# A change to a kernel

A Trainium2 kernel in Tile for eight cores. Each change is traced through the code before it is run; then its result is given, and at the end why.

## The inputs

From the reference program:

~~~python
D_MODEL = 1024
BATCH = 1
SEQ = 1024
DEPTH = 2
DIFF_HEADS = 4
DIFF_QK_DIM = 32
DIFF_V_DIM = 2 * DIFF_QK_DIM
ATTN_BLOCK = 128
DIL_HEADS = 6
DIL_HEAD_DIM = 64
DIL_PATTERNS = ((128, 1), (512, 4), (2048, 16))
DIL_BLOCK = 128
SSD_HEADS = 6
SSD_HEAD_DIM = 64
SSD_GROUPS = 2
SSD_HEADS_PER_GROUP = SSD_HEADS // SSD_GROUPS
SSD_STATE = 128
SSD_CONV = 4
SSD_CHUNK = 128
SSD_INNER = SSD_HEADS * SSD_HEAD_DIM
SSD_XBC = SSD_INNER + 2 * SSD_GROUPS * SSD_STATE
DIFF_WIDTH = DIFF_HEADS * DIFF_V_DIM
DIL_WIDTH = DIL_HEADS * DIL_HEAD_DIM
MIX_WIDTH = DIFF_WIDTH + DIL_WIDTH + SSD_INNER
IN_SIZES = (DIFF_HEADS * 2 * DIFF_QK_DIM, DIFF_HEADS * 2 * DIFF_QK_DIM, DIFF_WIDTH,
            DIL_WIDTH, DIL_WIDTH, DIL_WIDTH,
            SSD_INNER, SSD_XBC, SSD_HEADS)
IN_WIDTH = sum(IN_SIZES)
IN_OFFSETS = tuple(sum(IN_SIZES[:i + 1]) for i in range(len(IN_SIZES) - 1))
D_FF = 2816
FFN_CONV = 3
ROPE_THETA = 10000.0
NORM_EPS = 1e-6
~~~

The reference program's inputs, by name, type and shape, before any split over the cores:

~~~text
x: bfloat16 [1, 1024, 1024]
pre_mix_norm: bfloat16 [2, 1024]
w_in: bfloat16 [2, 1024, 3206]
diff_lambda: bfloat16 [2, 4, 32]
diff_head_norm: bfloat16 [2, 64]
ssd_conv_w: bfloat16 [2, 4, 896]
ssd_conv_b: bfloat16 [2, 896]
ssd_dt_bias: bfloat16 [2, 6]
ssd_A_log: bfloat16 [2, 6]
ssd_D: bfloat16 [2, 6]
ssd_norm: bfloat16 [2, 384]
w_out: bfloat16 [2, 1024, 1024]
post_mix_norm: bfloat16 [2, 1024]
pre_ffn_norm: bfloat16 [2, 1024]
ffn_up: bfloat16 [2, 1024, 5632]
ffn_conv_w: bfloat16 [2, 3, 5632]
ffn_conv_b: bfloat16 [2, 5632]
ffn_down: bfloat16 [2, 2816, 1024]
post_ffn_norm: bfloat16 [2, 1024]
~~~

## The kernel

This version passes the check below. Parts that the changes do not touch are left out, as marked.

~~~python
import math
from contextlib import ExitStack
import numpy as np
import ml_dtypes
import concourse.bass as bass
from concourse import mybir
BF = mybir.dt.bfloat16
HF = mybir.dt.float16
F32 = mybir.dt.float32
A = mybir.AluOpType
F = mybir.ActivationFunctionType
X = mybir.AxisListType.X
PSUM = bass.MemoryType.PSUM
GROUPS = [list(range(8))]
D = 1024
S = 1024
DFF = 2816
FC = 352
FT = (128, 128, 96)
NEG = -1.0e30
EPS = 1e-6
bf16 = ml_dtypes.bfloat16
DBG = None
def input_shard_spec():
    return {"x": (None, ("core_a", "core_b", "hbm"), None)}
def _tables():
# ... lines 27 to 31 left out
    for t in range(2):
# ... lines 33 to 43 left out
        perm[t, r ^ half, r] = 1.0
    def mult(dist, t):
        if t == 0:
            return (dist >= 0).astype(np.int64)
        c = ((dist <= 128).astype(np.int64) + ((dist % 4 == 0) & (dist <= 512)) + ((dist % 16 == 0) & (dist <= 2048)))
        return np.where(dist >= 0, c, 0)
# ... lines 50 to 56 left out
    fsq = np.stack([(r[:, None] <= r[None, :]), (r[:, None] > r[None, :]), np.ones((128, 128))], axis=1)
# ... lines 58 to 68 left out
def kernel(tc, ins, outs):
    nc = tc.nc
    T = {k: nc.inline_tensor(v, name=f"const_{k}") for k, v in _tables().items()}
    pid = nc.sync.partition_id()
    typ = nc.sync.snap(pid // 4)
    SYNC = mybir.DependencyInfo(mybir.DependencyClass.Sync, mybir.DependencyReason.DATA)
    NOSYNC = mybir.DependencyInfo(mybir.DependencyClass.NoSync, mybir.DependencyReason.DATA)
    def dbg(name, ap):
        if DBG is not None:
            DBG(tc, name, ap)
    def after(inst, *prev, info=SYNC):
        for p_ in prev:
            tc.add_manual_dep(inst.ins, p_.ins.name, info, reason="order")
    class Tables:
        cur = None
        load = None
        used = []
    def table(name):
        i = nc.scalar.preload_act_table_set(name)
        after(i, *Tables.used, info=NOSYNC)
        if Tables.load is not None:
            after(i, Tables.load, info=NOSYNC)
        Tables.load, Tables.used = i, []
    def act(out, in_, func, **kw):
        i = nc.scalar.activation(out, in_, func, **kw)
        if func in (F.Exp, F.Ln, F.Silu):
            after(i, Tables.load, info=NOSYNC)
            Tables.used.append(i)
        return i
    EXPSET, SILUSET = "natural_log_exp_and_others", "silu_and_others"
    with ExitStack() as es:
        cp = es.enter_context(tc.tile_pool(name="cp", bufs=1))
        wp = es.enter_context(tc.tile_pool(name="wp", bufs=1))
        hpool = es.enter_context(tc.tile_pool(name="hp", bufs=1))
        sp = es.enter_context(tc.tile_pool(name="sp", bufs=2))
        pb = es.enter_context(tc.tile_pool(name="pb", bufs=3, space=PSUM))
        ps = es.enter_context(tc.tile_pool(name="ps", bufs=2, space=PSUM))
        def big(shape=(128, 1024), dt=F32):
            return pb.tile(list(shape), dt, tag="big", name="big")
        def small(shape, dt=F32):
            return ps.tile(list(shape), dt, tag="sm", name="sm")
        def lnexp(ss, n, cols, tag):
            ln = sp.tile([128, cols], F32, name=f"ln_{tag}")
            act(ln[:], ss, F.Ln, bias=eps[:], scale=1.0 / n)
            rs = sp.tile([128, cols], F32, name=f"rs_{tag}")
            act(rs[:], ln[:], F.Exp, scale=-0.5)
            return rs
        xin = cp.tile([128, D], BF, name="xin")
        nc.sync.dma_start(out=xin[:], in_=ins["x"][0])
        grow = cp.tile([128, 128], BF, name="grow")
        nc.vector.memset(grow[:], 0.0)
        eye = cp.tile([128, 128], HF, name="eye")
        nc.scalar.dma_start(out=eye[:], in_=T["eye"][:])
        ident = eye[:]
        sq = cp.tile([128, 2, 128], BF, name="sq")
        nc.scalar.dma_start(out=sq[:], in_=T["sq"][:])
        causT, identb = (sq[:, i, :] for i in range(2))
        crow = cp.tile([128, 128], BF, name="crow")
        nc.vector.memset(crow[:], 0.0)
# ... lines 128 to 130 left out
        eps = cp.tile([128, 1], F32, name="eps")
        nc.vector.memset(eps[:], EPS)
        one = cp.tile([128, 1], F32, name="one")
# ... lines 134 to 137 left out
        gT = cp.tile([128, 32], F32, name="gT")
        nc.vector.tensor_copy(gT[:], gpt[:])
        W = [dict(), dict()]
        def load_qkv(l, which, *gate):
            if "qkv" not in W[l]:
                W[l]["qkv"] = wp.tile([128, 8, 3, 2, 64], BF, name="wqkv")
            w = W[l]["qkv"]
            src = ins["w_in"][l]
            for i, (d0, e0, e1) in enumerate(((0, 256, 64), (256, 384, 64), (512, 512, 64))):
                if i not in which:
                    continue
                offa = nc.sync.snap(pid * 64 + d0 + typ * (e0 + pid * e1))
                offb = nc.sync.snap(offa + typ * 64)
                for q, o in enumerate((offa, offb)):
                    after(nc.sync.dma_start(out=w[:, :, i, q, :], in_=src[:, bass.ds(o, 64)].rearrange("(k p) c -> p k c", p=128)), *gate)
        def load_ssd(l, *gate):
            w = wp.tile([128, 8, 1286], BF, name="wssd")
            for h in range(2):
                after(nc.sync.dma_start(out=w[:, 4 * h:4 * h + 4, :], in_=ins["w_in"][l, 512 * h:512 * h + 512, 1920:3206].rearrange("(k p) c -> p k c", p=128)), *gate)
            W[l]["ssd"] = w
        def load_out(l, *gate):
            w = wp.tile([128, 8, 1024], BF, name="wout")
            for h in range(2):
                after(nc.sync.dma_start(out=w[:, 4 * h:4 * h + 4, :], in_=ins["w_out"][l, 512 * h:512 * h + 512].rearrange("(k p) c -> p k c", p=128)), *gate)
            W[l]["out"] = w
        def load_up(l, *gate):
            w = wp.tile([128, 8, 2, FC], BF, name="wup")
            for gv in range(2):
                o = nc.sync.snap(pid * FC + gv * DFF)
                after(nc.sync.dma_start(out=w[:, :, gv, :], in_=ins["ffn_up"][l][:, bass.ds(o, FC)].rearrange("(k p) c -> p k c", p=128)), *gate)
            W[l]["up"] = w
        def load_down(l, fp, *gate):
            w = fp.tile([128, 8, 3, 1024], BF, name="wdown")
            for j in range(3):
                n = FT[j]
                after(nc.sync.dma_start(out=w[:n, :, j, :], in_=ins["ffn_down"][l].rearrange("(r c) d -> c r d", r=8)[j * 128:j * 128 + n]), *gate)
            W[l]["down"] = w
        load_qkv(0, (0, 1))
        x = cp.tile([128, D], F32, name="x")
        xb = cp.tile([128, D], BF, name="xin")
        def sumsq(src_halves, tag):
            ss = sp.tile([128, 2], F32, name=f"ss_{tag}")
            for h, s_ in enumerate(src_halves):
                jk = sp.tile([128, 512], BF, name="junk")
                nc.scalar.activation(jk[:], s_, F.Square, accum_out=ss[:, h:h + 1])
            tot = sp.tile([128, 1], F32, name=f"sst_{tag}")
            nc.vector.tensor_add(tot[:], ss[:, 0:1], ss[:, 1:2])
            return tot
        def make_h(ss, goff, xsrc):
            rs = lnexp(ss[:], D, 1, "h")
            xn = sp.tile([128, D], HF, name="xnorm", bufs=1)
            hts = []
            tiles = [hpool.tile([128, 8, 2, 128], HF, name=f"HT{i}") for i in range(4)]
            with tc.collective(replica_groups=GROUPS, shared_outs=[t[:] for t in tiles], sems=4) as cc:
                incs = []
                for h in range(2):
                    c = slice(512 * h, 512 * h + 512)
                    nc.vector.tensor_scalar(xn[:, c], xsrc[:, c], rs[:], None, op0=A.mult)
                    pt = small([128, 4, 128], HF)
                    for k in range(4):
                        nc.tensor.transpose(pt[:, k, :], xn[:, (4 * h + k) * 128:(4 * h + k + 1) * 128], ident)
                    ht = hpool.tile([128, 4, 128], HF, name=f"hT{h}")
                    nc.vector.tensor_mul(ht[:], pt[:], gT[:, goff + 4 * h:goff + 4 * h + 4].unsqueeze(2).broadcast_to([128, 4, 128]))
                    hts.append(ht)
                    for i in (2 * h, 2 * h + 1):
                        incs.append(cc.remote_dma_broadcast_einops(
                            tiles[i][:].rearrange("p r k t -> p r (k t)"),
                            ht[:, 2 * (i % 2):2 * (i % 2) + 2, :].rearrange("p k t -> p (k t)"),
                            remote_sem=cc.sems[i], repeat="R p f -> S p R f"))
                for i in range(4):
                    cc.wait_inc(cc.sems[i], incs[i], acquire=[tiles[i][:]])
                trig = cc.last_trigger
            return hts, tiles, trig
        def allgather(pool, src, n, name, dt=BF):
            t = pool.tile([128, 8, n], dt, name=name)
            with tc.collective(replica_groups=GROUPS, shared_outs=[t[:]], sems=1) as cc:
                inc = cc.remote_dma_broadcast_einops(t[:], src, remote_sem=cc.sems[0], repeat="R p f -> S p R f")
                cc.wait_inc(cc.sems[0], inc, acquire=[t[:]])
                trig = cc.last_trigger
            return t, trig
        def post_norm(pm, gain, last=False):
            ss = sumsq([pm[:, 0:512], pm[:, 512:1024]], "a")
            mg = hpool.tile([128, D], F32, name="mg")
            for h in range(2):
                c = slice(512 * h, 512 * h + 512)
                nc.vector.tensor_mul(mg[:, c], pm[:, c], gain[:, c])
            rs = lnexp(ss[:], D, 1, "p")
            for h in range(2):
                c = slice(512 * h, 512 * h + 512)
                dst = xb if last else x
                nc.vector.scalar_tensor_tensor(dst[:, c], mg[:, c], rs[:], x[:, c], op0=A.mult, op1=A.add)
            if last:
                return None
            return sumsq([x[:, 0:512], x[:, 512:1024]], "b")
        ss = sumsq([xin[:, 0:512], xin[:, 512:1024]], "b")
        H0 = make_h(ss, 0, xin)
        nc.vector.tensor_copy(x[:], xin[:])
        h0 = H0[2]
        gate0 = [h0]
        def load(dst, src, *gate):
            after(nc.sync.dma_start(out=dst, in_=src), *(gate or gate0))
        qsc = cp.tile([128, 1], F32, name="qsc")
        load(qsc[:], T["qsc"][bass.ds(typ, 1)].rearrange("o p b -> (o p) b"))
        perm = cp.tile([128, 128], HF, name="perm")
# ... lines 242 to 244 left out
        tabs = cp.tile([128, 2, S], HF, name="tabs")
        load(tabs[:], T["tabs"][bass.ds(typ, 1)].rearrange("o p a b -> (o p) a b"))
        maskq = cp.tile([128, S], F32, name="maskq")
        load(maskq[:], T["maskq"][bass.ds(typ, 1)].rearrange("o p b -> (o p) b"))
        brow = cp.tile([1, 2, 896], BF, name="brow")
        load(brow[:], ins["ssd_conv_b"][:, :].unsqueeze(0))
        sel = cp.tile([128, 80], F32, name="sel")
        load(sel[:], T["sel"][bass.ds(pid, 1)].rearrange("o b -> (o b)").partition_broadcast(128))
        fsq = cp.tile([128, 3, 128], F32, name="fsq")
        load(fsq[:], T["fsq"][:])
        ones65 = cp.tile([128, 128], HF, name="ones65")
# ... lines 256 to 258 left out
        cT = cp.tile([128, 56], F32, name="cT")
        nc.vector.tensor_copy(cT[:], cpt[:])
        def bcast(name, ap, n, dt=BF):
            t = cp.tile([128, n], dt, name=name)
            load(t[:], ap.partition_broadcast(128))
            return t
        P = [dict(), dict()]
        def load_params(l):
            p = P[l]
            p["dtb"] = bcast(f"dtb{l}", ins["ssd_dt_bias"][l], 6)
            p["al"] = bcast(f"alog{l}", ins["ssd_A_log"][l], 6)
            p["D"] = bcast(f"ssdD{l}", ins["ssd_D"][l], 6)
            p["ssdn"] = bcast(f"ssdn{l}", ins["ssd_norm"][l], 384)
            p["dh"] = bcast(f"dhn{l}", ins["diff_head_norm"][l], 64)
            p["lm"] = bcast(f"lam{l}", ins["diff_lambda"][l].rearrange("a b -> (a b)"), 128)
        def load_norms(l):
            p = P[l]
            p["pmn"] = bcast(f"pmn{l}", ins["post_mix_norm"][l], D)
            p["pfn"] = bcast(f"pfn{l}", ins["post_ffn_norm"][l], D)
            fr = p["fr"] = cp.tile([4, 2, FC], BF, name=f"frow{l}")
            for gv in range(2):
                o = nc.sync.snap(pid * FC + gv * DFF)
                load(fr[0:3, gv, :], ins["ffn_conv_w"][l][:, bass.ds(o, FC)])
                load(fr[3:4, gv, :], ins["ffn_conv_b"][l:l + 1, bass.ds(o, FC)])
        def derive_A(l):
            p = P[l]
            ea = cp.tile([128, 6], F32, name=f"ea{l}")
            act(ea[:], p["al"][:], F.Exp)
            p["A"] = cp.tile([128, 6], F32, name=f"A{l}")
            nc.vector.tensor_scalar_mul(p["A"][:], ea[:], -1.0)
        def derive(l):
            p = P[l]
            li = 0.8 - 0.6 * math.exp(-0.3 * l)
            lp = cp.tile([128, 2, 32], F32, name=f"lp{l}")
            lv = p["lm"][:].rearrange("p (a b c) -> p a b c", a=2, b=2)
            nc.vector.tensor_mul(lp[:], lv[:, :, 0, :], lv[:, :, 1, :])
            ls = cp.tile([128, 2], F32, name=f"ls{l}")
            nc.vector.reduce_sum(ls[:], lp[:], axis=X)
            le = cp.tile([128, 2], F32, name=f"le{l}")
            act(le[:], ls[:], F.Exp)
            p["nlam"] = cp.tile([128, 1], F32, name=f"nlam{l}")
            nc.vector.scalar_tensor_tensor(p["nlam"][:], le[:, 0:1], -1.0, le[:, 1:2], op0=A.mult, op1=A.add)
            nc.vector.tensor_scalar_add(p["nlam"][:], p["nlam"][:], -li)
            p["dhn"] = cp.tile([128, 64], F32, name=f"dhg{l}")
            nc.vector.tensor_scalar_mul(p["dhn"][:], p["dh"][:], 1.0 - li)
            fr = p["fr"]
            pt = small([128, 6, 4], BF)
            t = cp.tile([128, 6, 4], F32, name=f"fT{l}")
            for gv in range(2):
                for j in range(3):
                    n = FT[j]
                    nc.tensor.transpose(pt[:n, 3 * gv + j, :], fr[:, gv, 128 * j:128 * j + n], identb[0:4, 0:4])
            nc.vector.tensor_copy(t[:, 0:6:3, :], pt[:, 0:6:3, :])
            nc.vector.tensor_copy(t[:, 1:6:3, :], pt[:, 1:6:3, :])
            nc.vector.tensor_copy(t[:96, 2:6:3, :], pt[:96, 2:6:3, :])
            p["fT"] = t
        diags = [None, None]
        def make_diags(l, *gate):
            dg = cp.tile([128, 4, 7, 128], HF, name="cdiag")
            for m in range(7):
                w4 = cT[:, 28 * l + m:28 * l + 28:7]
                i_ = nc.gpsimd.tensor_mul(dg[:, :, m, :], ident.unsqueeze(1).broadcast_to([128, 4, 128]), w4.unsqueeze(2).broadcast_to([128, 4, 128]))
                after(i_, *gate, info=NOSYNC)
            diags[l] = dg
        make_diags(0)
        load_params(0)
        global_pool = []
        for l in range(2):
            p, w = P[l], W[l]
            if l == 0:
                hts, HT, trig_h = H0
            else:
                hts, HT, trig_h = make_h(ss, 8, x)
            table(SILUSET)
            mxs = ExitStack()
            mp = mxs.enter_context(tc.tile_pool(name=f"mx{l}", bufs=1, reuse_waits="tile"))
            order = tc.manual_schedule(engines={mybir.EngineType.PE, mybir.EngineType.Activation, mybir.EngineType.DVE})
            order.__enter__()
            wq, wssd = w["qkv"], w["ssd"]
            raw_ = mp.tile([128, 2, S], HF, name="PT", bufs=2)
            raw = [raw_[:, i, :] for i in range(2)]
            qk = [mp.tile([128, S], HF, name=f"qk{i}") for i in range(2)]
            QT, KT = qk
            pqk = []
            mneg = mp.tile([128, 8, 2], F32, name="mneg")
            den = mp.tile([128, 8, 2], F32, name="den")
            osrc = mp.tile([128, 8, 128], HF, name="osrc")
            V = mp.tile([128, 8, 128], HF, name="V")
            def proj_qk(c):
                pq = big((128, 2, 512))
                for k in range(8):
                    for i in range(2):
                        nc.tensor.matmul(pq[:, i, :], lhsT=wq[:, k, i].rearrange("p a b -> p (a b)"), rhs=HT[k // 2][:, 4 * c:4 * c + 4, k % 2, :], start=(k == 0), stop=(k == 7), skip_group_check=True)
                pqk.append(pq)
                cs = slice(512 * c, 512 * c + 512)
                nc.scalar.activation(raw[0][:, cs], pq[:, 0, :], F.Copy, scale=qsc[:])
                nc.scalar.activation(raw[1][:, cs], pq[:, 1, :], F.Copy)
            def rope(c):
                cs = slice(512 * c, 512 * c + 512)
                for i in range(2):
                    pw = small([128, 512])
                    nc.tensor.matmul(pw[:], lhsT=perm[:], rhs=raw[i][:, cs], start=True, stop=True)
                    t1 = mp.tile([128, 512], HF, name="ropet1", bufs=2)
                    nc.vector.tensor_mul(t1[:], raw[i][:, cs], tabs[:, 0, cs])
                    t2 = mp.tile([128, 512], HF, name="ropet2", bufs=2)
                    nc.vector.tensor_mul(t2[:], pw[:], tabs[:, 1, cs])
                    nc.vector.tensor_add(qk[i][:, cs], t1[:], t2[:])
            pvs = []
            def proj_v(c):
                if c == 0:
                    pvs.append(big((128, 8, 128)))
                pv = pvs[0]
                for t in range(4 * c, 4 * c + 4):
                    for k in range(8):
                        nc.tensor.matmul(pv[:, t, :], lhsT=HT[k // 2][:, t, k % 2, :], rhs=wq[:, k, 2].rearrange("p a b -> p (a b)"), start=(k == 0), stop=(k == 7))
                nc.scalar.activation(V[:, 4 * c:4 * c + 4, :], pv[:, 4 * c:4 * c + 4, :], F.Copy)
            Pq, PTs, Sc = {}, {}, {}
            def score(qb):
                n = (qb + 1) * 128
                if n <= 512:
                    b = big((128, 2, 512))
                    pss = [b[:, 0, :], b[:, 1, :]]
                else:
                    pss = [big()[:, :], big()[:, :]]
                for k0 in range(0, n, 512):
                    kn = min(512, n - k0)
                    for a in range(2):
                        nc.tensor.matmul(pss[a][:, k0:k0 + kn], lhsT=QT[64 * a:64 * a + 64, qb * 128:qb * 128 + 128], rhs=KT[64 * a:64 * a + 64, k0:k0 + kn], start=True, stop=True)
                sc = Sc[qb] = mp.tile([128, 2, S], F32, name="sc", bufs=2)
                for a in range(2):
                    nc.vector.tensor_tensor_reduce(out=sc[:, a, :n], in0=pss[a][:, :n], in1=maskq[:, (7 - qb) * 128:], scale=-1.0, scalar=-NEG, op0=A.add, op1=A.min, accum_out=mneg[:, qb, a:a + 1])
            def expo(qb):
                n = (qb + 1) * 128
                sc = Sc.pop(qb)
                pq = Pq[qb] = mp.tile([128, 2, S], HF, name="pq", bufs=3)
                for a in range(2):
                    act(pq[:, a, :n], sc[:, a, :n], F.Exp, scale=-1.0, bias=mneg[:, qb, a:a + 1], accum_out=den[:, qb, a:a + 1])
            def trans(qb):
                pq = Pq.pop(qb)
                nb = qb + 1
                pt = big((128, 2, 8, 128), HF)
                PT = PTs[qb] = mp.tile([128, 2, 8, 128], HF, name="PT", bufs=2)
                for a in range(2):
                    for kb in range(nb):
                        nc.tensor.transpose(pt[:, a, kb, :], pq[:, a, kb * 128:kb * 128 + 128], ident)
                if qb < 2:
                    nc.scalar.activation(PT[:, :, :nb, :], pt[:, :, :nb, :], F.Copy)
                else:
                    nc.scalar.activation(PT[:, 0, :nb, :], pt[:, 0, :nb, :], F.Copy)
                    nc.vector.tensor_copy(PT[:, 1, :nb, :], pt[:, 1, :nb, :])
            def av(qb):
                PT = PTs.pop(qb)
                rd = sp.tile([128, 2, 1], F32, name="rden")
                nc.vector.reciprocal(rd[:], den[:, qb, :].unsqueeze(2))
                po = small([128, 2, 64])
                for a in range(2):
                    for kb in range(qb + 1):
                        nc.tensor.matmul(po[:, a, :], lhsT=PT[:, a, kb, :], rhs=V[:, kb, 64 * a:64 * a + 64], start=(kb == 0), stop=(kb == qb))
                nc.vector.tensor_mul(osrc[:, qb, :].rearrange("p (a d) -> p a d", a=2), po[:], rd[:].broadcast_to([128, 2, 64]))
            def mt(shape, dt_, name):
                return mp.tile(list(shape), dt_, name=name)
            xs = mt([128, 7, 132], HF, "xs")
            siz = mt([128, 384], F32, "siz")
            dtx = mt([128, 6], F32, "dtx")
            cvs = mt([128, 7, 128], HF, "cvs")
            xn = mt([128, 5, 128], HF, "xn")
            xh = xn[:, 0:3, :].rearrange("p a (b c) -> p (a b) c", b=2)
            dt, a_, nab, edt, ldt, tot_ = (mt([128, 6], F32, n_) for n_ in ("dt", "a_", "nab", "edt", "ldt", "tot"))
            ag = mt([128, 6, 128], F32, "ag")
            eac = mt([128, 12], F32, "eac")
            st8 = mt([128, 396], BF, "st8")
            xdt = mt([128, 6, 64], HF, "xdt")
            yd = mt([128, 6, 64], F32, "yd")
            G = mt([128, 6, 128], BF, "G")
            R = {}
            def ssd_proj():
                px = big((128, 8, 128))
                for m in range(7):
                    for k in range(8):
                        nc.tensor.matmul(px[:, m, :], lhsT=wssd[:, k, 384 + m * 128:384 + (m + 1) * 128], rhs=hts[k // 4][:, k % 4, :], start=(k == 0), stop=(k == 7))
                hs = mt([128, 7, 3], HF, "hs")
                nc.vector.tensor_copy(hs[:], px[:, 0:7, 125:128])
                nc.scalar.activation(xs[:, :, 3:131], px[:, 0:7, :], F.Copy)
                R["halo"], _ = allgather(mp, hs[:].rearrange("p a b -> p (a b)"), 21, "halo", HF)
                pz = small([128, 390])
                for k in range(8):
                    nc.tensor.matmul(pz[:, 0:384], lhsT=hts[k // 4][:, k % 4, :], rhs=wssd[:, k, 0:384], start=(k == 0), stop=(k == 7))
                for k in range(8):
                    nc.tensor.matmul(pz[:, 384:390], lhsT=hts[k // 4][:, k % 4, :], rhs=wssd[:, k, 1280:1286], start=(k == 0), stop=(k == 7))
                act(siz[:], pz[:, 0:384], F.Silu)
                nc.vector.tensor_add(dtx[:], pz[:, 384:390], p["dtb"][:])
                nc.vector.scalar_tensor_tensor(nab[:], dtx[:], -1.0, dtx[:], op0=A.mult, op1=A.min)
            def ssd_halo():
                hpd = mt([128, 21, 8], F32, "hpd")
                nc.vector.tensor_mul(hpd[:], R["halo"][:].rearrange("p r f -> p f r"), sel[:, 72:80].unsqueeze(1).broadcast_to([128, 21, 8]))
                with nc.allow_low_precision("one nonzero term"):
                    nc.vector.reduce_sum(xs[:, :, 0:3], hpd[:].rearrange("p (a b) r -> p a b r", a=7), axis=X)
            def ssd_conv():
                pcv = big((128, 8, 128))
                for m in range(7):
                    nc.tensor.matmul(pcv[:, m, :], lhsT=brow[:, l, 128 * m:128 * m + 128], rhs=ones65[0:1, :], start=True, stop=False)
                    for j in range(4):
                        nc.tensor.matmul(pcv[:, m, :], lhsT=diags[l][:, j, m, :], rhs=xs[:, m, j:j + 128], start=False, stop=(j == 3))
                act(cvs[:], pcv[:, 0:7, :], F.Silu)
                table(EXPSET)
                derive_A(l)
                act(edt[:], nab[:], F.Exp)
                act(ldt[:], edt[:], F.Ln, bias=one[:])
            def ssd_dt():
                nc.vector.scalar_tensor_tensor(dt[:], dtx[:], 0.0, ldt[:], op0=A.max, op1=A.add)
                nc.vector.tensor_mul(a_[:], dt[:], p["A"][:])
                nc.gpsimd.tensor_mul(ag[:], fsq[:, 1:2, :].broadcast_to([128, 6, 128]), a_[:].unsqueeze(2).broadcast_to([128, 6, 128]))
            def ssd_tok():
                ptn = small([128, 5, 128], HF)
                for m in range(5):
                    nc.tensor.transpose(ptn[:, m, :], cvs[:, m, :], ident)
                nc.vector.tensor_copy(xn[:], ptn[:])
                pc = small([128, 18])
                for i in range(3):
                    nc.tensor.matmul(pc[:, 6 * i:6 * i + 6], lhsT=fsq[:, i, :], rhs=a_[:], start=True, stop=True)
                act(eac[:], pc[:, 0:12], F.Exp)
                nc.vector.tensor_copy(tot_[:], pc[:, 12:18])
                nc.vector.tensor_copy(st8[:, 384:390], tot_[:])
                nc.vector.tensor_sub(st8[:, 390:396], tot_[:], st8[:, 384:390])
                nc.vector.tensor_mul(xdt[:], xh, dt[:].unsqueeze(2).broadcast_to([128, 6, 64]))
            def ssd_xdd():
                xdd = R["xdd"] = mt([128, 6, 64], BF, "xdd")
                nc.vector.tensor_mul(xdd[:], xdt[:], eac[:, 6:12].unsqueeze(2).broadcast_to([128, 6, 64]))
            def ssd_state():
                xdd = R["xdd"]
                pst = small([128, 2, 192])
                for g in range(2):
                    nc.tensor.matmul(pst[:, g, :], lhsT=xn[:, 3 + g, :], rhs=xdd[:, 3 * g:3 * g + 3, :].rearrange("p a b -> p (a b)"), start=True, stop=True)
                nc.scalar.activation(st8[:, 0:384], pst[:].rearrange("p a b -> p (a b)"), F.Copy)
                R["sta"], R["trig"] = allgather(mp, st8[:], 396, "sta")
            def ssd_cb():
                pcb = small([128, 2, 128])
                for g in range(2):
                    nc.tensor.matmul(pcb[:, g, :], lhsT=cvs[:, 3 + g, :], rhs=cvs[:, 5 + g, :], start=True, stop=True)
                cbm = R["cbm"] = mt([128, 2, 128], BF, "cbm")
                nc.vector.tensor_mul(cbm[:], pcb[:], causT.unsqueeze(1).broadcast_to([128, 2, 128]))
            def ssd_decay():
                pl = big((128, 8, 128))
                for h in range(6):
                    nc.tensor.matmul(pl[:, h, :], lhsT=ag[:, h, :], rhs=fsq[:, 0, :], start=True, stop=True)
                E = mt([128, 6, 128], BF, "E")
                act(E[:], pl[:, 0:6, :], F.Exp)
                cbm = R["cbm"]
                for g in range(2):
                    nc.gpsimd.tensor_mul(G[:, 3 * g:3 * g + 3, :], E[:, 3 * g:3 * g + 3, :], cbm[:, g:g + 1, :].broadcast_to([128, 3, 128]))
                nc.gpsimd.tensor_mul(yd[:], xh, p["D"][:].unsqueeze(2).broadcast_to([128, 6, 64]))
            def ssd_yd():
                pyd = small([128, 6, 64])
                for h in range(6):
                    nc.tensor.matmul(pyd[:, h, :], lhsT=G[:, h, :], rhs=xdt[:, h, :], start=True, stop=True)
                nc.vector.tensor_add(yd[:], yd[:], pyd[:])
            def ssd_weights():
                sta = R["sta"]
                tt = mt([128, 8, 6], F32, "tt")
                nc.vector.tensor_add(tt[:], sta[:, :, 384:390], sta[:, :, 390:396])
                wt = mt([128, 8, 6, 8], F32, "E")
                nc.vector.tensor_mul(wt[:], tt[:].rearrange("p j h -> p h j").unsqueeze(1).broadcast_to([128, 8, 6, 8]), sel[:, 0:64].rearrange("p (c j) -> p c j", c=8).unsqueeze(2).broadcast_to([128, 8, 6, 8]))
                ws = mt([128, 8, 6], F32, "ws")
                nc.vector.reduce_sum(ws[:], wt[:], axis=X)
                we = R["we"] = mt([128, 8, 6], F32, "we")
                act(we[:], ws[:], F.Exp)
            def ssd_prev():
                global_pool.clear()
                sta, we = R["sta"], R["we"]
                nc.vector.tensor_mul(we[:], we[:], sel[:, 64:72].unsqueeze(2).broadcast_to([128, 8, 6]))
                pr = R["pr"] = sta[:, :, 0:384].rearrange("p c (a b) -> p c a b", a=6)
                for c in (0, 4, 1, 5, 2, 6, 3, 7):
                    eng = nc.vector if c >= 5 else nc.gpsimd
                    i_ = eng.tensor_mul(pr[:, c], pr[:, c], we[:, c, :].unsqueeze(2).broadcast_to([128, 6, 64]))
                    if c < 5:
                        global_pool.append(i_)
            def ssd_out1():
                pr = R["pr"]
                ppv = small([128, 384])
                for n_, c in enumerate((5, 6, 7, 0, 4, 1, 2, 3)):
                    nc.tensor.matmul(ppv[:], lhsT=identb, rhs=pr[:, c].rearrange("p a b -> p (a b)"), start=(n_ == 0), stop=(n_ == 7))
                prev = R["prev"] = mt([128, 384], BF, "prev")
                nc.scalar.activation(prev[:], ppv[:], F.Copy)
            def ssd_out2():
                prev = R["prev"]
                pyo = small([128, 6, 64])
                for g in range(2):
                    nc.tensor.matmul(pyo[:, 3 * g:3 * g + 3, :].rearrange("p a b -> p (a b)"), lhsT=cvs[:, 5 + g, :], rhs=prev[:, 192 * g:192 * g + 192], start=True, stop=True)
                y = mt([128, 6, 64], F32, "y")
                nc.vector.tensor_mul(y[:], pyo[:], eac[:, 0:6].unsqueeze(2).broadcast_to([128, 6, 64]))
                nc.vector.tensor_add(y[:], y[:], yd[:])
                yf = R["yf"] = y[:].rearrange("p a b -> p (a b)")
                nc.vector.tensor_mul(yf, yf, siz[:])
                ssg = mt([128, 2], F32, "ssg")
                for g in range(2):
                    jk = sp.tile([128, 512], BF, name="junk")
                    nc.scalar.activation(jk[:, :192], yf[:, 192 * g:192 * g + 192], F.Square, accum_out=ssg[:, g:g + 1])
                R["rsg"] = lnexp(ssg[:], 192, 2, "g")
            osd = mt([128, 384], HF, "osd")
            def ssd_out3():
                yf, rsg = R["yf"], R["rsg"]
                for g in range(2):
                    gs = slice(192 * g, 192 * g + 192)
                    nc.vector.scalar_tensor_tensor(osd[:, gs], yf[:, gs], rsg[:, g:g + 1], p["ssdn"][:, gs], op0=A.mult, op1=A.mult)
                dbg(f"osd{l}", osd[:])
            if l == 0:
                proj_qk(0)
                proj_qk(1)
                proj_v(0)
                proj_v(1)
                ssd_proj()
                rope(0)
                rope(1)
                ssd_halo()
                score(7)
                ssd_conv()
            else:
                ssd_proj()
                proj_qk(0)
                ssd_halo()
                proj_qk(1)
                rope(0)
                ssd_conv()
                rope(1)
                proj_v(0)
                proj_v(1)
                score(7)
            ssd_dt()
            expo(7)
            ssd_tok()
            ssd_xdd()
            score(6)
            ssd_state()
            if l == 0:
                gate0[0] = R["trig"]
# ... lines 594 to 597 left out
            if l == 0:
                load_norms(1)
            trans(7)
            expo(6)
            ssd_cb()
            score(5)
            ssd_decay()
            av(7)
            trans(6)
            expo(5)
            score(4)
            av(6)
            ssd_yd()
            trans(5)
            expo(4)
            score(3)
            ssd_weights()
            av(5)
            trans(4)
            expo(3)
            ssd_prev()
            score(2)
            av(4)
            trans(3)
            expo(2)
            score(1)
            score(0)
            expo(1)
            expo(0)
            ssd_out1()
            av(3)
            trans(2)
            ssd_out2()
            trans(1)
            av(2)
            ssd_out3()
            trans(0)
            av(1)
            av(0)
            dbg(f"osrc{l}", osrc[:].rearrange("p a b -> p (a b)"))
            og = mp.tile([128, 8, 128], HF, name="og")
            with tc.collective(replica_groups=GROUPS, shared_outs=[og[:]], sems=1) as cc:
                inc = cc.remote_dma_broadcast_einops(og[:], osrc[:], remote_sem=cc.sems[0], rearrange="R P S F -> S P R F")
                cc.wait_inc(cc.sems[0], inc, acquire=[og[:]])
            derive(l)
            order.__exit__(None, None, None)
            od = mp.tile([128, 4, 64], F32, name="od")
            nc.vector.scalar_tensor_tensor(od[:], og[:, 0:4, 64:128], p["nlam"][:], og[:, 0:4, 0:64], op0=A.mult, op1=A.add)
            oq = mp.tile([128, 4, 64], F32, name="oq")
            nc.vector.tensor_mul(oq[:], od[:], od[:])
            sso = mp.tile([128, 4], F32, name="sso")
            nc.vector.reduce_sum(sso[:], oq[:], axis=X)
            rso = lnexp(sso[:], 64, 4, "o")
            nc.vector.tensor_mul(od[:], od[:], rso[:].unsqueeze(2).broadcast_to([128, 4, 64]))
            odb = mp.tile([128, 4, 64], HF, name="odb")
            nc.vector.tensor_mul(odb[:], od[:], p["dhn"][:].unsqueeze(1).broadcast_to([128, 4, 64]))
            dbg(f"od{l}", odb[:].rearrange("p a b -> p (a b)"))
            odf = odb[:].rearrange("p a b -> p (a b)")
            srcs = [osd[:, 0:128], osd[:, 128:256], osd[:, 256:384], og[:, 4, :], og[:, 5, :], og[:, 6, :], odf[:, 0:128], odf[:, 128:256]]
            kidx = [5, 6, 7, 2, 3, 4, 0, 1]
            mT = mp.tile([128, 8, 128], HF, name="V")
            for a0, a1 in ((0, 3), (3, 6), (6, 8)):
                pt = small([128, 4, 128], HF)
                for i in range(a0, a1):
                    nc.tensor.transpose(pt[:, i - a0, :], srcs[i], ident)
                nc.vector.tensor_copy(mT[:, a0:a1, :], pt[:, 0:a1 - a0, :])
            pmx = big()
            for i, c in [(i, c) for i in range(6) for c in range(2)] + [(i, c) for c in range(2) for i in (6, 7)]:
                    nc.tensor.matmul(pmx[:, 512 * c:512 * c + 512], lhsT=mT[:, i, :], rhs=w["out"][:, kidx[i], 512 * c:512 * c + 512], start=(i == 0), stop=(i == 7), skip_group_check=True)
            mxs.close()
            ss = post_norm(pmx, p["pmn"])
            dbg(f"x{l}", x[:])
            hts, HT, trig_f = make_h(ss, 16 + 8 * l, x)
            table(SILUSET)
            if l == 0:
                make_diags(1, global_pool[-1])
            ffs = ExitStack()
            fp = ffs.enter_context(tc.tile_pool(name=f"ff{l}", bufs=1, reuse_waits="tile"))
            load_down(l, fp, trig_f)
            wup, wd, fT = w["up"], w["down"], p["fT"]
            aTs = [fp.tile([128, 8, 128], BF, name=f"aT{j}") for j in range(3)]
            pu = {}
            order = [(0, 0), (1, 0), (0, 1), (1, 1), (0, 2), (1, 2)]
            with tc.collective(replica_groups=GROUPS, shared_outs=[t[:] for t in aTs], sems=3) as cc:
                def conv(gv, j):
                    n = FT[j]
                    u = pu.pop((gv, j))
                    f_ = fT[:n, 3 * gv + j, :]
                    acc = fp.tile([128, S], F32, name="acc", bufs=3)
                    nc.scalar.activation(acc[:n, :], u[:n, :], F.Identity, scale=f_[:, 2:3], bias=f_[:, 3:4])
                    nc.vector.scalar_tensor_tensor(acc[:n, 1:], u[:n, :S - 1], f_[:, 1:2], acc[:n, 1:], op0=A.mult, op1=A.add)
                    nc.vector.scalar_tensor_tensor(acc[:n, 2:], u[:n, :S - 2], f_[:, 0:1], acc[:n, 2:], op0=A.mult, op1=A.add)
                    return acc
                def mmul(gv, j, k):
                    n = FT[j]
                    for c in range(2):
                        nc.tensor.matmul(pu[(gv, j)][:n, 512 * c:512 * c + 512], lhsT=wup[:, k, gv, 128 * j:128 * j + n], rhs=HT[k // 2][:, 4 * c:4 * c + 4, k % 2, :], start=(k == 0), stop=(k == 7), skip_group_check=True)
# ... lines 695 to 701 left out
                for i, (gv, j) in enumerate(order):
# ... lines 703 to 708 left out
                    if gv == 0:
                        sg = fp.tile([128, S], BF, name="sg", bufs=2)
                        act(sg[:n, :], acc[:n, :], F.Silu)
                        sgs[j] = sg
                    else:
                        at = fp.tile([128, 8, 128], BF, name=f"at{j}")
                        nc.vector.tensor_mul(at[:n].rearrange("p a b -> p (a b)"), sgs[j][:n, :], acc[:n, :])
                        incs.append(cc.remote_dma_broadcast_einops(aTs[j][:n], at[:n], remote_sem=cc.sems[j], rearrange="R P S F -> S P R F"))
                table(EXPSET)
                for j in range(3):
                    cc.wait_inc(cc.sems[j], incs[j], acquire=[aTs[j][:]])
                trig_a = cc.last_trigger
            if l == 0:
                load_ssd(1, trig_a)
                load_qkv(1, (0, 1, 2), trig_a)
            pd = big()
            for j in range(3):
                n = FT[j]
                for r, c in ([(r, c) for r in range(8) for c in range(2)] if j < 2 else [(r, c) for c in range(2) for r in range(8)]):
                        nc.tensor.matmul(pd[:, 512 * c:512 * c + 512], lhsT=aTs[j][:n, r, :], rhs=wd[:n, r, j, 512 * c:512 * c + 512], start=(j == 0 and r == 0), stop=(j == 2 and r == 7), skip_group_check=True)
            ffs.close()
            ss = post_norm(pd, p["pfn"], last=(l == 1))
            dbg(f"xf{l}", x[:])
        outg = [hpool.tile([128, 8, 256], BF, name=f"HT{i}") for i in range(4)]
        with tc.collective(replica_groups=GROUPS, shared_outs=[t[:] for t in outg], sems=4) as cc:
            incs = []
            for i in range(4):
                incs.append(cc.remote_dma_broadcast_einops(outg[i][:], xb[:, 256 * i:256 * i + 256], remote_sem=cc.sems[i], repeat="R p f -> S p R f"))
            for i in range(4):
                cc.wait_inc(cc.sems[i], incs[i], acquire=[outg[i][:]])
# ... lines 739 to 741 left out
~~~

## The check

Each version is built for the chip and then run in the instruction-level simulator with its race detector on. The run must end, and the outputs must be finite and agree with the reference within bounds. A version can fail by a data race, a semaphore race, a deadlock, NaN or inf, wrong values, a read of memory that it has not written, or a refusal by the build. The simulator fills memory that was never written with NaN and refuses most reads of bytes that still belong to an earlier tile. Tile gives a tile its slot at its first write; tiles of one tag take their slots in the order in which the code first writes them, while other ready work may be reordered; a deadlock over slots is found when the kernel is built.

## Change 1, to the kernel above

~~~diff
--- before.py
+++ after.py
@@ -101,12 +101,21 @@
         wp = es.enter_context(tc.tile_pool(name="wp", bufs=1))
         hpool = es.enter_context(tc.tile_pool(name="hp", bufs=1))
         sp = es.enter_context(tc.tile_pool(name="sp", bufs=2))
-        pb = es.enter_context(tc.tile_pool(name="pb", bufs=3, space=PSUM))
-        ps = es.enter_context(tc.tile_pool(name="ps", bufs=2, space=PSUM))
+        psum = {}
+        nphase = [0]
+        def phase(nb):
+            if "st" in psum:
+                psum["st"].close()
+            st = psum["st"] = ExitStack()
+            i_ = nphase[0]
+            nphase[0] += 1
+            psum["b"] = st.enter_context(tc.tile_pool(name=f"pb{i_}", bufs=nb, space=PSUM, reuse_waits="tile"))
+            psum["s"] = st.enter_context(tc.tile_pool(name=f"ps{i_}", bufs=8 - 2 * nb, space=PSUM, reuse_waits="tile"))
+        phase(2)
         def big(shape=(128, 1024), dt=F32):
-            return pb.tile(list(shape), dt, tag="big", name="big")
+            return psum["b"].tile(list(shape), dt, tag="big", name="big")
         def small(shape, dt=F32):
-            return ps.tile(list(shape), dt, tag="sm", name="sm")
+            return psum["s"].tile(list(shape), dt, tag="sm", name="sm")
         def lnexp(ss, n, cols, tag):
             ln = sp.tile([128, cols], F32, name=f"ln_{tag}")
             act(ln[:], ss, F.Ln, bias=eps[:], scale=1.0 / n)
@@ -216,19 +225,29 @@
                 trig = cc.last_trigger
             return t, trig
         def post_norm(pm, gain, last=False):
-            ss = sumsq([pm[:, 0:512], pm[:, 512:1024]], "a")
+            ss = sp.tile([128, 2], F32, name="ss_a")
             mg = hpool.tile([128, D], F32, name="mg")
             for h in range(2):
                 c = slice(512 * h, 512 * h + 512)
+                jk = sp.tile([128, 512], BF, name="junk")
+                nc.scalar.activation(jk[:], pm[:, c], F.Square, accum_out=ss[:, h:h + 1])
                 nc.vector.tensor_mul(mg[:, c], pm[:, c], gain[:, c])
-            rs = lnexp(ss[:], D, 1, "p")
+            tot = sp.tile([128, 1], F32, name="sst_a")
+            nc.vector.tensor_add(tot[:], ss[:, 0:1], ss[:, 1:2])
+            rs = lnexp(tot[:], D, 1, "p")
+            ss = sp.tile([128, 2], F32, name="ss_b")
             for h in range(2):
                 c = slice(512 * h, 512 * h + 512)
                 dst = xb if last else x
                 nc.vector.scalar_tensor_tensor(dst[:, c], mg[:, c], rs[:], x[:, c], op0=A.mult, op1=A.add)
+                if not last:
+                    jk = sp.tile([128, 512], BF, name="junk")
+                    nc.scalar.activation(jk[:], x[:, c], F.Square, accum_out=ss[:, h:h + 1])
             if last:
                 return None
-            return sumsq([x[:, 0:512], x[:, 512:1024]], "b")
+            tot = sp.tile([128, 1], F32, name="sst_b")
+            nc.vector.tensor_add(tot[:], ss[:, 0:1], ss[:, 1:2])
+            return tot
         ss = sumsq([xin[:, 0:512], xin[:, 512:1024]], "b")
         H0 = make_h(ss, 0, xin)
         nc.vector.tensor_copy(x[:], xin[:])
@@ -335,8 +354,7 @@
             order = tc.manual_schedule(engines={mybir.EngineType.PE, mybir.EngineType.Activation, mybir.EngineType.DVE})
             order.__enter__()
             wq, wssd = w["qkv"], w["ssd"]
-            raw_ = mp.tile([128, 2, S], HF, name="PT", bufs=2)
-            raw = [raw_[:, i, :] for i in range(2)]
+            raw = [mp.tile([128, S], HF, name=f"PT{i}", bufs=2)[:] for i in range(2)]
             qk = [mp.tile([128, S], HF, name=f"qk{i}") for i in range(2)]
             QT, KT = qk
             pqk = []
@@ -363,15 +381,12 @@
                     t2 = mp.tile([128, 512], HF, name="ropet2", bufs=2)
                     nc.vector.tensor_mul(t2[:], pw[:], tabs[:, 1, cs])
                     nc.vector.tensor_add(qk[i][:, cs], t1[:], t2[:])
-            pvs = []
             def proj_v(c):
-                if c == 0:
-                    pvs.append(big((128, 8, 128)))
-                pv = pvs[0]
+                pv = small([128, 4, 128])
                 for t in range(4 * c, 4 * c + 4):
                     for k in range(8):
-                        nc.tensor.matmul(pv[:, t, :], lhsT=HT[k // 2][:, t, k % 2, :], rhs=wq[:, k, 2].rearrange("p a b -> p (a b)"), start=(k == 0), stop=(k == 7))
-                nc.scalar.activation(V[:, 4 * c:4 * c + 4, :], pv[:, 4 * c:4 * c + 4, :], F.Copy)
+                        nc.tensor.matmul(pv[:, t - 4 * c, :], lhsT=HT[k // 2][:, t, k % 2, :], rhs=wq[:, k, 2].rearrange("p a b -> p (a b)"), start=(k == 0), stop=(k == 7))
+                nc.scalar.activation(V[:, 4 * c:4 * c + 4, :], pv[:], F.Copy)
             Pq, PTs, Sc = {}, {}, {}
             def score(qb):
                 n = (qb + 1) * 128
@@ -396,16 +411,26 @@
             def trans(qb):
                 pq = Pq.pop(qb)
                 nb = qb + 1
-                pt = big((128, 2, 8, 128), HF)
-                PT = PTs[qb] = mp.tile([128, 2, 8, 128], HF, name="PT", bufs=2)
+                PTs[qb] = []
+                if qb < 4:
+                    pt = small([128, 2, nb, 128], HF)
+                    PT = mp.tile([128, 2, nb, 128], HF, name="PT1", bufs=2)
+                    for a in range(2):
+                        for kb in range(nb):
+                            nc.tensor.transpose(pt[:, a, kb, :], pq[:, a, kb * 128:kb * 128 + 128], ident)
+                        PTs[qb].append(PT[:, a])
+                    nc.scalar.activation(PT[:], pt[:], F.Copy)
+                    return
                 for a in range(2):
+                    pt = small([128, nb, 128], HF)
+                    PT = mp.tile([128, nb, 128], HF, name=f"PT{a}", bufs=2)
                     for kb in range(nb):
-                        nc.tensor.transpose(pt[:, a, kb, :], pq[:, a, kb * 128:kb * 128 + 128], ident)
-                if qb < 2:
-                    nc.scalar.activation(PT[:, :, :nb, :], pt[:, :, :nb, :], F.Copy)
-                else:
-                    nc.scalar.activation(PT[:, 0, :nb, :], pt[:, 0, :nb, :], F.Copy)
-                    nc.vector.tensor_copy(PT[:, 1, :nb, :], pt[:, 1, :nb, :])
+                        nc.tensor.transpose(pt[:, kb, :], pq[:, a, kb * 128:kb * 128 + 128], ident)
+                    if a == 0:
+                        nc.scalar.activation(PT[:], pt[:], F.Copy)
+                    else:
+                        nc.vector.tensor_copy(PT[:], pt[:])
+                    PTs[qb].append(PT[:])
             def av(qb):
                 PT = PTs.pop(qb)
                 rd = sp.tile([128, 2, 1], F32, name="rden")
@@ -413,7 +438,7 @@
                 po = small([128, 2, 64])
                 for a in range(2):
                     for kb in range(qb + 1):
-                        nc.tensor.matmul(po[:, a, :], lhsT=PT[:, a, kb, :], rhs=V[:, kb, 64 * a:64 * a + 64], start=(kb == 0), stop=(kb == qb))
+                        nc.tensor.matmul(po[:, a, :], lhsT=PT[a][:, kb, :], rhs=V[:, kb, 64 * a:64 * a + 64], start=(kb == 0), stop=(kb == qb))
                 nc.vector.tensor_mul(osrc[:, qb, :].rearrange("p (a d) -> p a d", a=2), po[:], rd[:].broadcast_to([128, 2, 64]))
             def mt(shape, dt_, name):
                 return mp.tile(list(shape), dt_, name=name)
@@ -424,7 +449,7 @@
             xn = mt([128, 5, 128], HF, "xn")
             xh = xn[:, 0:3, :].rearrange("p a (b c) -> p (a b) c", b=2)
             dt, a_, nab, edt, ldt, tot_ = (mt([128, 6], F32, n_) for n_ in ("dt", "a_", "nab", "edt", "ldt", "tot"))
-            ag = mt([128, 6, 128], F32, "ag")
+            ag = mt([128, 6, 128], HF, "ag")
             eac = mt([128, 12], F32, "eac")
             st8 = mt([128, 396], BF, "st8")
             xdt = mt([128, 6, 64], HF, "xdt")
@@ -500,7 +525,7 @@
             def ssd_decay():
                 pl = big((128, 8, 128))
                 for h in range(6):
-                    nc.tensor.matmul(pl[:, h, :], lhsT=ag[:, h, :], rhs=fsq[:, 0, :], start=True, stop=True)
+                    nc.tensor.matmul(pl[:, h, :], lhsT=ag[:, h, :], rhs=causT, start=True, stop=True)
                 E = mt([128, 6, 128], BF, "E")
                 act(E[:], pl[:, 0:6, :], F.Exp)
                 cbm = R["cbm"]
@@ -570,24 +595,25 @@
                 rope(0)
                 rope(1)
                 ssd_halo()
+                ssd_conv()
+                ssd_dt()
                 score(7)
-                ssd_conv()
             else:
                 ssd_proj()
                 proj_qk(0)
+                proj_qk(1)
                 ssd_halo()
-                proj_qk(1)
                 rope(0)
+                proj_v(0)
+                rope(1)
                 ssd_conv()
-                rope(1)
-                proj_v(0)
+                ssd_dt()
+                score(7)
                 proj_v(1)
-                score(7)
-            ssd_dt()
+            ssd_tok()
             expo(7)
-            ssd_tok()
+            score(6)
             ssd_xdd()
-            score(6)
             ssd_state()
             if l == 0:
                 gate0[0] = R["trig"]
@@ -599,39 +625,39 @@
                 load_norms(1)
             trans(7)
             expo(6)
+            score(5)
             ssd_cb()
-            score(5)
             ssd_decay()
+            expo(5)
+            trans(6)
             av(7)
-            trans(6)
-            expo(5)
             score(4)
+            expo(4)
+            trans(5)
             av(6)
+            score(3)
+            expo(3)
             ssd_yd()
-            trans(5)
-            expo(4)
-            score(3)
             ssd_weights()
+            trans(4)
             av(5)
-            trans(4)
-            expo(3)
             ssd_prev()
             score(2)
-            av(4)
-            trans(3)
-            expo(2)
             score(1)
             score(0)
+            expo(2)
+            trans(3)
+            av(4)
+            ssd_out1()
             expo(1)
             expo(0)
-            ssd_out1()
-            av(3)
             trans(2)
             ssd_out2()
+            av(3)
             trans(1)
+            trans(0)
+            ssd_out3()
             av(2)
-            ssd_out3()
-            trans(0)
             av(1)
             av(0)
             dbg(f"osrc{l}", osrc[:].rearrange("p a b -> p (a b)"))
@@ -640,33 +666,46 @@
                 inc = cc.remote_dma_broadcast_einops(og[:], osrc[:], remote_sem=cc.sems[0], rearrange="R P S F -> S P R F")
                 cc.wait_inc(cc.sems[0], inc, acquire=[og[:]])
             derive(l)
-            order.__exit__(None, None, None)
             od = mp.tile([128, 4, 64], F32, name="od")
-            nc.vector.scalar_tensor_tensor(od[:], og[:, 0:4, 64:128], p["nlam"][:], og[:, 0:4, 0:64], op0=A.mult, op1=A.add)
             oq = mp.tile([128, 4, 64], F32, name="oq")
-            nc.vector.tensor_mul(oq[:], od[:], od[:])
             sso = mp.tile([128, 4], F32, name="sso")
-            nc.vector.reduce_sum(sso[:], oq[:], axis=X)
-            rso = lnexp(sso[:], 64, 4, "o")
-            nc.vector.tensor_mul(od[:], od[:], rso[:].unsqueeze(2).broadcast_to([128, 4, 64]))
             odb = mp.tile([128, 4, 64], HF, name="odb")
-            nc.vector.tensor_mul(odb[:], od[:], p["dhn"][:].unsqueeze(1).broadcast_to([128, 4, 64]))
-            dbg(f"od{l}", odb[:].rearrange("p a b -> p (a b)"))
             odf = odb[:].rearrange("p a b -> p (a b)")
             srcs = [osd[:, 0:128], osd[:, 128:256], osd[:, 256:384], og[:, 4, :], og[:, 5, :], og[:, 6, :], odf[:, 0:128], odf[:, 128:256]]
             kidx = [5, 6, 7, 2, 3, 4, 0, 1]
-            mT = mp.tile([128, 8, 128], HF, name="V")
-            for a0, a1 in ((0, 3), (3, 6), (6, 8)):
+            mT = [mp.tile([128, n_, 128], HF, name=f"mT{i_}") for i_, n_ in enumerate((3, 3, 2))]
+            pmx = big()
+            def tr(a0, a1, g):
                 pt = small([128, 4, 128], HF)
                 for i in range(a0, a1):
                     nc.tensor.transpose(pt[:, i - a0, :], srcs[i], ident)
-                nc.vector.tensor_copy(mT[:, a0:a1, :], pt[:, 0:a1 - a0, :])
-            pmx = big()
-            for i, c in [(i, c) for i in range(6) for c in range(2)] + [(i, c) for c in range(2) for i in (6, 7)]:
-                    nc.tensor.matmul(pmx[:, 512 * c:512 * c + 512], lhsT=mT[:, i, :], rhs=w["out"][:, kidx[i], 512 * c:512 * c + 512], start=(i == 0), stop=(i == 7), skip_group_check=True)
+                nc.vector.tensor_copy(mT[g][:], pt[:, 0:a1 - a0, :])
+            def om(i, c):
+                nc.tensor.matmul(pmx[:, 512 * c:512 * c + 512], lhsT=mT[i // 3][:, i % 3, :], rhs=w["out"][:, kidx[i], 512 * c:512 * c + 512], start=(i == 0), stop=(i == 7), skip_group_check=True)
+            tr(0, 3, 0)
+            for i in range(3):
+                om(i, 0)
+                om(i, 1)
+            nc.vector.scalar_tensor_tensor(od[:], og[:, 0:4, 64:128], p["nlam"][:], og[:, 0:4, 0:64], op0=A.mult, op1=A.add)
+            nc.vector.tensor_mul(oq[:], od[:], od[:])
+            nc.vector.reduce_sum(sso[:], oq[:], axis=X)
+            rso = lnexp(sso[:], 64, 4, "o")
+            tr(3, 6, 1)
+            for i in range(3, 6):
+                om(i, 0)
+                om(i, 1)
+            for h in range(4):
+                nc.vector.scalar_tensor_tensor(odb[:, h, :], od[:, h, :], rso[:, h:h + 1], p["dhn"][:], op0=A.mult, op1=A.mult)
+            dbg(f"od{l}", odb[:].rearrange("p a b -> p (a b)"))
+            tr(6, 8, 2)
+            for c in range(2):
+                om(6, c)
+                om(7, c)
             mxs.close()
             ss = post_norm(pmx, p["pmn"])
+            order.__exit__(None, None, None)
             dbg(f"x{l}", x[:])
+            phase(3)
             hts, HT, trig_f = make_h(ss, 16 + 8 * l, x)
             table(SILUSET)
             if l == 0:
@@ -728,7 +767,10 @@
                         nc.tensor.matmul(pd[:, 512 * c:512 * c + 512], lhsT=aTs[j][:n, r, :], rhs=wd[:n, r, j, 512 * c:512 * c + 512], start=(j == 0 and r == 0), stop=(j == 2 and r == 7), skip_group_check=True)
             ffs.close()
             ss = post_norm(pd, p["pfn"], last=(l == 1))
+            if l == 0:
+                phase(2)
             dbg(f"xf{l}", x[:])
+        psum["st"].close()
         outg = [hpool.tile([128, 8, 256], BF, name=f"HT{i}") for i in range(4)]
         with tc.collective(replica_groups=GROUPS, shared_outs=[t[:] for t in outg], sems=4) as cc:
             incs = []
~~~

### Trace

1. Hunks in order.
 - Pools: `pb`/`ps` become `phase(nb)`, with `nb` big tiles and `8 - 2 * nb` small.
 - `post_norm`: squares interleaved per half; tags ss_a, sst_a, ss_b, sst_b, junk.
 - `raw`: from one PT tile to tags PT0 and PT1, two buffers each.
 - `proj_v`: one small tile per call.
 - `trans`/`av`: small PSUM tiles; PT is a list.
 - `ag`: fp16; `ssd_decay` multiplies by `causT`.
 - Stage order in both layers.
 - Output projection: `mT` in three tiles, `tr`/`om`, per-head `odb`; the schedule now ends after `post_norm`.
 - `phase(3)`, `phase(2)` and the final close.

2. Banks. A big tile is 1024 x 4 = 4096 bytes, two banks. Phase 2: 2 x 2 + 4 = 8. Phase 3: 3 x 2 + 2 = 8. Small shapes: `pv` 4 x 128 x 4 = 2048 bytes; `trans(7)` 8 x 128 x 2 = 2048; `trans(3)` 2 x 4 x 128 x 2 = 2048. Each fits the one bank of 2 KiB that the Trainium skill's PSUM page allows a matmul output.

3. Can a phase change take a bank with a reader outstanding? `phase(3)` follows `post_norm(pmx, ...)`, so the readers of `pmx` are traced by then, and the new pools carry `reuse_waits="tile"`, as the mx and ff pools do. `phase(2)` follows the readers of `pd`. The final close comes after the last `post_norm`, and the printed tail uses only `xb` and `outg`. The FFN tiles, partly in left-out lines, run with three big tiles as before.

4. Accumulation groups. `pv` holds four groups in one bank, each with `start=(k == 0)`. The loop over k is inside the loop over t, so a group is finished before the next clears the bits. `po` likewise: a outside, kb inside. `pmx` has `start=(i == 0)` once in each of its two banks, and the transposes between go to other tiles. No partial sum is lost.

5. Big slots, two of them. Layer 0: pq0, pq1, px (needs pq0's ACT copies), pcv (needs pq1's), then score(7) takes two, needing px's readers (`hs`, `xs`) and pcv's Silu, all written earlier. Layer 1: px, pq0, pq1, pcv, score(7); again each owner's readers come earlier in the code. In the middle, `pl` needs a tile of score(5), freed by its DVE reduction. score(2), score(1), score(0) take one each; score(0) needs score(2)'s reduction, earlier on DVE. No PE wait points at later code.

6. `sc`, two slots: 7→0, 6→1, 5→0, 4→1, 3→0, 2→1, 1→0, 0→1. score(0) must have the slot of score(2), whose reader `expo(2)` is now written after `score(0)`. Is that a cycle? The waiting instruction is DVE's reduction; the release is ACT's Exp. ACT before it holds expo(3), the `we` Exp and the `trans(4)` copy, and expo(2) itself needs DVE's score(2). All of that precedes score(0) on every engine. `pq`, three slots, gives expo(2) the slot of pq(5), freed by `trans(5)` earlier. DVE stalls until ACT arrives, but no cycle forms.

7. PT1, two slots, counting raw as 0: 7→1, 6→2, 5→3, 4→4, 3→5, 2→6, 1→7, 0→8. trans(5) needs av(7), trans(4) av(6), trans(3) av(5), trans(2) av(4), trans(1) av(3): each is earlier. trans(0) needs av(2), which is written later. The waiter is ACT's copy, and the release comes from PE's av(2) matmuls, which need PT(2) (an earlier ACT copy), `V` and a small slot. Small tiles before it: pyo, po(3), pt(1), pt(0), po(2). Four back is pyo, read by DVE's `y` multiply, which is earlier. po(1) needs po(3), and po(0) needs pt(1), copied by ACT before trans(0). PE's av(2) matmuls depend on no ACT instruction after the blocked copy. DVE's `ssd_out3` needs `rsg`, which ACT computes before trans(1). The chain ends.

8. PT0 runs only to trans(4): index 4 needs trans(6)'s tile, freed by av(6). Layout: PT1 for qb < 4 is `[128, 2, nb, 128]`, and `PT[:, a]` gives `[128, nb, 128]`, which `PT[a][:, kb, :]` indexes; for qb ≥ 4 the tile itself has that shape. Every kb up to qb is written before av reads it. The transposes write contiguous runs of 128 fp16, an even length from an aligned word, so the paired-write warning of the PSUM page does not bite.

9. `ag` in fp16: GpSimd writes SBUF only. PE takes fp16 against bf16 `causT`, a mix that `ssd_out2` (`cvs` HF with `prev` BF) already contains. `causT` comes from the left-out `_tables`, but its use as the mask on `pcb` [s, l] makes it s ≤ l, the pattern of printed `fsq[:, 0]`. Ones and zeros are exact in bf16. Rounding each `a_` by up to 2^-11 relative shifts an exponent near -1 by under 0.0005, below the bf16 rounding of `E`. The cross-core state path still uses F32 `a_`.

10. Stage order. `ssd_dt` follows `ssd_conv`, which writes `ldt`. Layer 1's `ssd_conv` still holds the last Silu before `table(EXPSET)`; later ACT copies use Copy. `proj_v(1)` precedes av(7). `ssd_weights` reuses tag E after `ssd_decay`'s GpSimd readers.

11. Output projection. `mT[i // 3][:, i % 3, :]`: i = 0 → tile 0 row 0, i = 5 → tile 1 row 2, i = 7 → tile 2 row 1, within (3, 3, 2). `tr(0, 3)` reads only `osd`, `tr(3, 6)` reads `og` after its acquire, `tr(6, 8)` reads `odb` after four writes. Each `odb[:, h]` is od × rso × dhn, the old product. `od` waits for `nlam` from `derive`. SBUF: `mT` adds 2048 bytes, `ag` saves 1536, PT stays at 8 KiB: growth 512 bytes, and the total cannot be formed.

12. `post_norm`: ACT squares and DVE multiplies of one PSUM half belong to one tile, so Tile orders them by bank. Both `ss` columns are written before `tot`. With `last`, `ss_b` is never written or read, so it needs no slot. `order.__exit__` runs before the name `order` becomes a list.

13. Weighing: the riskiest accesses are the trans(0) PT1 write, ahead of `av(2)` in the code, and the score(0) `sc` write, ahead of `expo(2)`. Each waits for another engine whose stream reaches the release independently: `av(2)` needs only PT(2), `V` and pyo's slot. No race, stale read or wrong index was found. A pass is forecast, with slot handling in the build as the remaining risk.

Verdict before the run: it passes the check (chance of passing: 82 in 100).

### Result

The version passed the check.

## Why change 1 passed

A near version deadlocked:

~~~text
concourse.bass_interp.DeadlockException: Deadlock detected!
Tile big_1666 (needed by I-1668, InstMatmult from kernel.py::404) is waiting for a slot of tag 'big' (without tag= or offset=, a tile's tag is its name) of pool 'pb2' (bufs=2); all of that tag's slots are held by big_1570, big_1665.
If the tiles on a line above must be live at the same time, raise bufs= for their tag or give some of them another tag.
Core 0, ins I-1669, InstMatmult from kernel.py::404 deadlocked waiting for instruction I-1668, InstMatmult from kernel.py::404 to start in instruction I-1669
[cut]
~~~

From that version to this one:

~~~diff
--- before.py
+++ after.py
@@ -382,13 +382,10 @@
                     nc.vector.tensor_mul(t2[:], pw[:], tabs[:, 1, cs])
                     nc.vector.tensor_add(qk[i][:, cs], t1[:], t2[:])
-            pvs = []
             def proj_v(c):
-                if c == 0:
-                    pvs.append(big((128, 8, 128)))
-                pv = pvs[0]
+                pv = small([128, 4, 128])
                 for t in range(4 * c, 4 * c + 4):
                     for k in range(8):
-                        nc.tensor.matmul(pv[:, t, :], lhsT=HT[k // 2][:, t, k % 2, :], rhs=wq[:, k, 2].rearrange("p a b -> p (a b)"), start=(k == 0), stop=(k == 7))
-                nc.scalar.activation(V[:, 4 * c:4 * c + 4, :], pv[:, 4 * c:4 * c + 4, :], F.Copy)
+                        nc.tensor.matmul(pv[:, t - 4 * c, :], lhsT=HT[k // 2][:, t, k % 2, :], rhs=wq[:, k, 2].rearrange("p a b -> p (a b)"), start=(k == 0), stop=(k == 7))
+                nc.scalar.activation(V[:, 4 * c:4 * c + 4, :], pv[:], F.Copy)
             Pq, PTs, Sc = {}, {}, {}
             def score(qb):
~~~

The place most easily broken is `score(7)` in layer 1. `phase(2)` gives tag 'big' two slots, `score(7)` takes both with `pss = [big()[:, :], big()[:, :]]`, and the new order puts it between `proj_v(0)` and `proj_v(1)`. The line that keeps this right is `pv = small([128, 4, 128])`: each call owns a one-bank tile, read by its own `nc.scalar.activation(V[:, 4 * c:4 * c + 4, :], pv[:], F.Copy)`, so no big tile spans the two calls.

The near version made one `big((128, 8, 128))` at c == 0 and kept it for c == 1. Its message says 'big' of 'pb2' (bufs=2) is held by big_1570 and big_1665 while big_1666 waits. 'pb2' is the third `phase` call, so layer 1. The message does not name the tiles, but counted from the hunk header of the diff, line 404 of that version is the matmul in `score`. The only difference from the passing version is `pv`, and `score(7)` is the only `score` call before `proj_v(1)`. So big_1665 and big_1666 are the two tiles of `score(7)`, and big_1570 is the shared `pv`, the only other big tile with accesses still to come. The second tile then waits for `pv`, whose last writes and copy are in `proj_v(1)`; those writes come later in the manual PE order.

The deciding rule, from the message and the code: a tile holds its slot until its last access, and that access must not stand behind an instruction waiting for the slot. The original kernel had three big slots and both `proj_v` calls before `score(7)`.

The trace in hindsight. The forecast was right. Step 5 decided it: for layer 1 it lists px, pq0, pq1, pcv, then `score(7)` with two tiles, and `pv` is rightly absent because step 1 moved it to a small tile. It does not name the span from `proj_v(0)` to `proj_v(1)` as the risk. Recounted: 8 banks in both phases; `sc` slot 1 for `score(2)` and `score(0)`; PT1 index 8 waiting on index 6; growth 2048 - 1536 = 512 bytes. Step 9 inferred the `causT` pattern from its use as the mask on `pcb`, because its table is left out. The pass settles, at the build, the slot doubts of steps 6 and 7 and, in the simulator, the accuracy of fp16 `ag`; the chip was not run.

To carry over. When pool slots are cut and stages reordered under a manual schedule, check every tile shared by two calls: count the slots requested between its first and last use, and make sure its release does not stand behind one of those requests.
